# A change to a kernel

A Trainium2 kernel in raw Bass. Each change is traced through the code before it is run; then its result is given, and at the end why.

## The inputs

From the reference program:

~~~python
D_MODEL = 1024
BATCH = 1
SEQ = 256
DEPTH = 2
GRID_W = 64
CTX_LEN = 256
MIX_WIDTH = D_MODEL
A_WIDTH = MIX_WIDTH // 2
B_WIDTH = MIX_WIDTH - A_WIDTH
SHORT_CONV_W = 3
CONFORMER_CONV_W = 31
AB_IN = 3 * A_WIDTH + 2 * B_WIDTH
C_HEAD_DIM = 64
C_V_DIM = 2 * C_HEAD_DIM
C_HEADS = (MIX_WIDTH // 2) // C_V_DIM
C_QK = C_HEADS * 2 * C_HEAD_DIM
C_V = C_HEADS * C_V_DIM
HY_WIDTH = MIX_WIDTH - C_V
CD_IN = 2 * C_QK + C_V + 3 * HY_WIDTH
Q_BLOCK = 128
ROPE_THETA = 10000.0
HY_BANDS = 16
HY_EMB = 2 * HY_BANDS + 1
HY_ORDER = 64
HY_MIN_DECAY = math.log(1e-2) / 1.5
HY_MAX_DECAY = math.log(1e-2) / 0.3
N_EXPERTS = 16
EXPERT_FF = 1024
EC_CAPACITY = 2
NORM_EPS = 1e-6
SUBLN_EPS = 1e-5
NA_HEADS = 8
NA_HEAD_DIM = 64
NA_WIN_ROWS = 8
NA_WIN_COLS = 16
NA_QCOL_BLOCK = NA_WIN_COLS
NA_KCOL_BLOCK = 2 * NA_WIN_COLS
SW_HEADS = 8
SW_KV_HEADS = 2
SW_HEAD_DIM = 64
SW_WINDOW = 128
SW_BLOCK = 128
REL_BUCKETS = 32
REL_MAX_DIST = 128
D_FF = 2816
N_BRANCHES = 2
EPS = 1e-6
NEG = -1e30
def setup_inputs(seed=0):
    out = dict(first_inputs(seed))
    for name, value in second_inputs(seed + 1).items():
        if name != "x":
            out[name + "_2"] = value
    return out
def setup_inputs(seed=0):
    import zlib
    import numpy as np
    out = dict(_drawn_inputs(seed))
    spreads = {}
    factors = {'conv_b_bias': 7.278,
     'ln_b_g': 2.731,
     'ln_b_b': 8.0,
     'g_q': 4.969,
     'g_k': 5.701,
     'lam_q2': 8.0,
     'lam_k2': 6.277,
     'g_subln': 3.351,
     'hf_b1': 3.569,
     'hf_freq': 4.902,
     'hf_b2': 2.731,
     'mix_norm_2': 3.719,
     'b_gate_2': 8.0,
     'na_q_norm_2': 8.0,
     'na_k_norm_2': 8.0,
     'na_rpb_2': 4.141,
     'sw_q_norm_2': 8.0,
     'sw_k_norm_2': 8.0,
     'sw_sink_2': 8.0,
     't5_rel_table_2': 8.0}
    for name, (base, spread) in spreads.items():
        noise = np.random.default_rng([zlib.crc32(name.encode()), seed]).standard_normal(out[name].shape)
        drawn = base * np.exp(spread * noise) if base else spread * noise
        out[name] = jnp.asarray(drawn.astype(out[name].dtype))
    for name, factor in factors.items():
        out[name] = (out[name] * factor).astype(out[name].dtype)
    return out
~~~

## The kernel

This version passes the check below. Parts that the changes do not touch are left out, as marked.

~~~python
import math
import numpy as np
import concourse.bass as bass
from concourse import mybir
F32 = mybir.dt.float32
ACT = mybir.ActivationFunctionType
ALU = mybir.AluOpType
AX = mybir.AxisListType
P = 128
D = 1024
KB = D // P
T = 256
NS = 2
# ... lines 14 to 17 left out
NE, CAP = 16, 32
# ... lines 19 to 22 left out
GRID = 64
# ... lines 24 to 35 left out
    at, out = 0, {}
# ... lines 37 to 47 left out
KEPT, NKEPT = columns(("ident", P), ("ones", P), ("halves", P), ("rope_swap", P), ("slot_no", CAP))
# ... lines 49 to 79 left out
def kept_constants():
    halves = np.kron(np.eye(2), np.ones((DH, DH)))
# ... lines 82 to 85 left out
    return np.concatenate([np.eye(P), np.ones((P, P)), halves, swap, slot_no], axis=1).astype(np.float32)
# ... lines 87 to 98 left out
def middle_constants():
# ... lines 100 to 102 left out
    row, col = (tok // GRID).astype(f32), (tok % GRID).astype(f32)
    f = np.arange(P) % DH
    ang = np.where((f < 32)[:, None], row[None], col[None]).astype(f32) * inv[f % 16][:, None]
# ... lines 106 to 121 left out
class Signal:
    def __init__(self, nc, name, known, unit=1):
        self.name, self.unit, self.n = name, unit, 0
        self.sem = nc.alloc_semaphore(name)
        self.known, self.table = known.get(name), {}
    def up(self, key=None, steps=1):
        self.n += steps * self.unit
        if key is not None:
            assert key not in self.table, key
            self.table[key] = self.n
        return self.sem, steps * self.unit
    def at(self, key):
        return self.sem, 1 if self.known is None else self.known[key]
    def now(self):
        return self.sem, self.n
class Engine:
    def __init__(self, eng):
        self.eng, self.seen = eng, {}
    def wait_ge(self, sem, value):
        if value > self.seen.get(sem.name, 0):
            self.seen[sem.name] = value
            self.eng.wait_ge(sem, value)
class Box:
    pass
def chunk_plan(a):
    plan = []
    def add(name, src):
        plan.append((name, src, src.shape[0] // P))
# ... lines 150 to 158 stand in the diff
                for q in range(KB // 2):
                    rows = w[l, e, :, 2 * P * q:2 * P * (q + 1)] if (e, which) == (NE - 1, 2) else w[l, e, 2 * P * q:2 * P * (q + 1), :]
                    add(("expert", l, e, which, q), rows)
    column = lambda g, j: a["w_in_ab"][0][:, AW * AB_COLUMN[g] + P * j:AW * AB_COLUMN[g] + P * j + P]
    step = lambda kind, j: add(("in_ab", kind, j), np.concatenate([column(g, j) for g in AB_GROUPS[kind]], axis=1))
    for c in range(KB // 2):
        for h in range(2):
            add(("ada_columns", h, c), a["w_ada"][0, :, D * h + 256 * c:D * h + 256 * c + 256])
        if c < FIRST_STEPS:
            step(*AB_STEPS[c])
    for n, (kind, j) in enumerate(AB_STEPS):
        if n >= FIRST_STEPS:
            step(kind, j)
        for l, pair, q in AB_QUARTERS[n] if n >= FIRST_STEPS else []:
            ada_quarter(l, pair, q)
        if n == FIRST_STEPS - 1:
            for l, pair, q in sum(AB_QUARTERS[:FIRST_STEPS], []):
                ada_quarter(l, pair, q)
    for jp in dict.fromkeys(j // 2 for j in AB_OUT_ORDER):
# ... lines 178 to 194 stand in the diff
        for c in range(FB // 2):
            add(("gate", l, n, c), gate[:, 256 * c:256 * c + 256])
            add(("up", l, n, c), up[:, 256 * c:256 * c + 256])
        for c in range(FB // 2):
            add(("down", l, n, c), down[256 * c:256 * c + 256, :])
    for l in range(LAYERS):
        ffn(l, 1)
        for c in (0, 1, 2, 3, 6, 7, 8, 4, 5, *range(9, 17)):
            add(("in_2", l, c), a["w_in_2"][l][:, 256 * c:256 * c + 256])
        for n, w in (("na", a["w_branch_na_2"]), ("sw", a["w_branch_sw_2"])):
            for c in range(2):
                add(("branch", l, n, c), w[l][:, 512 * c:512 * c + 512])
        for c in range(KB // 2):
# ... lines 208 to 213 stand in the diff
_QUARTERS = [(l, pair, q) for l, pair in ((0, 1), (0, 2), (1, 0)) for q in range(KB // 2)]
AB_QUARTERS = [_QUARTERS[n:n + 1] for n in range(4)] + [_QUARTERS[n:n + 2] for n in range(4, 12, 2)]
CONVS = ((0, 0), (0, 1), (1, 0), (1, 1), (0, 2), (1, 2))
def conv_chunk(c, n):
    return 1536 + (512, 1024, 0)[n] + 256 * c
WEIGHT_SUMS = (4, 5)
PRODUCTS = ((0, 1, 2), (3, 4, 5))
FIRST_BANK, TURN_BANK = 6, 7
# ... lines 222 to 245 left out
def pack_stream(plan):
    out = np.empty((len(plan), P * SLOT), np.float32)
    for i, n in transfers(plan):
        to = out[i:i + n].reshape(P, n, SLOT)
        for c, (_, src, k) in enumerate(plan[i:i + n]):
            to[:, c] = src.reshape(k, P, -1).transpose(1, 0, 2).reshape(P, SLOT)
    return out.reshape(-1)
def memory(nc):
    M = Box()
# ... lines 255 to 265 left out
        at = top[0]
# ... lines 267 to 276 left out
    M.ring = [hold(f"ring{s}", 2 * SLOT) for s in range(SLOTS // 2)]
    M.H, M.U = hold("hidden", NS, KB, T), hold("normed", NS, KB, T)
    M.vec, M.kept = hold("vectors", NVEC), hold("kept", NKEPT)
    M.lvec = hold("layer_vectors", LAYERS, NLVEC)
    M.sinks = hold("sinks", LAYERS, SW_H)
    modulation = top[0]
    M.MOD = hold("modulation", 2, 6, KB, NS)
    M.FOLD = hold("folded_gains", 2, 2, KB, NS)
    M.small = hold("small", 256)
    M.cond = M.small.rearrange("p (k m) -> p k m", k=KB)
    M.eps = hold("epsilons", 2)
    arena = top[0]
    assert arena + 4 * ARENA <= nc.sbuf_usable_end
    M.banks = [nc.alloc_psum_tensor(f"bank{b}", [P, 512], F32) for b in range(8)]
    end1 = ARENA - NMIDDLE - 2048 - TT * 2 * T
    far = Carve(end1, ARENA)
    M.dft, M.HF = far("dft", TT, 2 * T), far("filter_freq", 4, AW)
    M.COS, M.SIN = far("cos", T), far("sin", T)
    at = far.at
    M.idft, M.htok = far("idft", 4, T), Carve(at, ARENA)("hf_taps", TT, AW)
    ab = M.ab = Box()
    c = Carve(0, end1)
    M.ada_row, M.ada_turned = c("ada_row", 512), c("ada_turned", 2, 32)
# ... lines 300 to 312 left out
    ab.ones = ab.mean[:, 0:P]
    ab.decay = ab.Y[:, JB:JB + TT, :]
    M.moe = []
    for l in range(2):
        m = Box()
        S = NS - l
        m.streams = tuple(range(S))
        n = 2 * S * KB * NE + 2 * S * NE + 16
        c = Carve(end1 - n, end1)
        m.WR, m.shift, m.groups = c(f"moe{l}_router", S, KB, 2, NE), c(f"moe{l}_shift", S * NE), c(f"moe{l}_groups", S * NE)
        m.root, m.rinv = c(f"moe{l}_root", 8), c(f"moe{l}_rinv", 8)
        m.U2T = (M.U if S == NS else M.U[:, 0:1]).rearrange("p s k t -> p (s k t)").rearrange("p (b d) -> p b d", d=D)
# ... lines 325 to 331 left out
        at = -(-third.at // 8) * 8
# ... lines 333 to 336 left out
        m.YG = (last if l else third)(f"moe{l}_results", S, D)
# ... lines 338 to 340 left out
        if l:
            m.ada_row, m.ada_turned = last("ada_late_row", 2 * P), last("ada_late_turned", 2 * 4 * NS)
        c = Carve(at, at + 2048)
        m.W0, m.W1, m.mask, m.cum, m.ones_row = (c(f"moe{l}_{n}", T) for n in ("top0", "top1", "mask", "cum", "ones"))
# ... lines 345 to 347 left out
    M.more_ring = {0: [[chunk("ring_filter_freq", end1 + TT * 2 * T), chunk("ring_pads", -(-low // 8) * 8)],
                       [chunk("ring_z", -(-low // 8) * 8 + SLOT), chunk("ring_filter", -(-high // 8) * 8)]],
                   1: [[put("ring_low", arena + 4 * n, 2 * SLOT)], [put("ring_high", arena + 4 * (n + 2 * SLOT), 2 * SLOT)],
                       [put("ring_far", arena + 4 * end1, 2 * SLOT)],
                       [M.H[:, 1].rearrange("p k t -> p (k t)"), M.U[:, 1].rearrange("p k t -> p (k t)")]]}
# ... lines 353 to 357 left out
    cd.Q, cd.K, cd.V = c("cd_q", HEADS, T), c("cd_k", HEADS, NS * T), c("cd_v", NS * TT, HEADS * P)
# ... lines 359 to 368 left out
    M.squares = {"moe0": ab.sq, "moe1": m.SG.rearrange("p (n t) -> p n t", n=2), "cd": cd.sq}
    cd.last_sq = [M.moe[0].SG, cd.sq[:, 1], cd.sq[:, 0]]
    M.squares_sum = {"moe0": ab.SG, "moe1": m.HT.rearrange("p a b -> p (a b)")[:, 0:T], "cd": cd.rinv}
# ... lines 372 to 399 left out
    y.sq = spare[:, 0:1024].rearrange("p (n t) -> p n t", n=2)
    y.sq8, y.sq8_heads = M.H[:, 1], heads[:, 0:KB * T].rearrange("p (n t) -> p n t", t=T)
    y.hid = spare[:, 0:512].rearrange("p (t n) -> p t n", t=TT)
    y.SC = [spare[:, 512 * n:512 * n + 512].rearrange("p (t k) -> p t k", t=TT) for n in range(2)]
    y.PT = [spare[:, 1024 + 512 * n:1536 + 512 * n].rearrange("p (k q) -> p k q", k=TT) for n in range(2)]
    y.t1 = [y.KA[:, 2 * n:2 * n + 2, :] for n in range(2)]
    y.g8, y.stats = [M.small[:, 2 * l:2 * l + 2] for l in range(LAYERS)], M.small[:, 16:16 + 16 * 8]
    y.rinv_t = M.small[:, 144:144 + TT]
# ... lines 408 to 415 stand in the diff
CD_FIRST = KB - 3
SHIFT_BANK = (3, 1)
ADA_BANKS = {(l, pair): (6, 7) for l, pair in ((0, 1), (0, 2), (1, 0))} | {(1, 1): (3, 4)}
SPECTRUM_BANK = {0: 2, 2: 3, 1: 0, 3: 1}
TIME_BANK = (6, 0, 1, 7)
SWAP_BANK = {"k": (6, 7, 6, 7), "q": (6, 7, 4, 5)}
def vec_of(M):
    def vec(name, i=0, n=1):
        at = VEC[name][0] + i
        return M.vec[:, at:at + n]
    return vec
def kept_of(M, name):
    at, n = KEPT[name]
# ... lines 429 to 431 left out
        at = LVEC[name][0] + i
# ... lines 433 to 446 left out
    S = Box()
    S.tensor = Signal(nc, "tensor_done", known)
    S.scalar = Signal(nc, "scalar_done", known)
    S.vector = Signal(nc, "vector_done", known)
    S.pool = Signal(nc, "pool_done", known)
    S.chunk = Signal(nc, "chunk_free", known)
    S.landed = [Signal(nc, f"landed{s}", known, 16) for s in range(SLOTS + 12)]
    S.into = {n: Signal(nc, f"in_{n}", known, 16) for n in
              ("vectors", "kept", "x", "ctx", "filter", "decay", "dft", "middle", "idft", "layers", "late", "sw_bias", "na_bias")}
    S.distance = Signal(nc, "out_distance", known, 16)
    S.sent = Signal(nc, "out_sent", known, 16)
    return S
class Ring:
    def __init__(self, plan, M, S):
        self.plan, self.S = plan, S
        self.index = {name: i for i, (name, _, _) in enumerate(plan)}
# ... lines 463 to 466 left out
        at = lambda *name: self.index[name] // 2
        come = self.come = [at("expert", 0, 0, 0, 0), at("expert", 1, 0, 0, 0) + 2]
        go = [at("expert", 0, NE // 2, 0, 0), at("gate", 0, 1, 0)]
        waiting, self.place, self.before = list(range(own)), {}, {}
        last = {}
        for p in range(-(-len(plan) // 2)):
# ... lines 473 to 479 left out
            self.place[p], self.before[p] = x, last.get(x)
# ... lines 481 to 483 left out
        at = i % 2
# ... lines 485 to 488 left out
        before = self.before[i // 2]
# ... lines 490 to 493 left out
    def tile(self, name):
        i = self.index[name]
        return self.slots(i, 1)[0][0].rearrange("p (k n) -> p k n", k=self.plan[i][2])
# ... lines 497 to 545 left out
def tensor_program(nc, M, S, ring):
    pe = Engine(nc.tensor)
    done, V, A, I = S.tensor, S.vector, S.scalar, S.into
    vec, bank = vec_of(M), M.banks
    ident, ones, halves, swap = (kept_of(M, n) for n in ("ident", "ones", "halves", "rope_swap"))
    U = M.U
    def mm(o, lhsT, rhs, start, stop):
        return nc.tensor.matmul(o, lhsT, rhs, start=start, stop=stop, skip_group_check=True)
    def turn(o, x):
        return nc.tensor.transpose(o, x, ident[0:x.shape[0], 0:x.shape[0]])
    def sum_of_squares(name, l, b, squares):
        pe.wait_ge(*V.at((name, l, "squares")))
        mm(bank[b][:, 0:T], ones, squares[:, 0, :], True, True).then_inc(*done.up((name, l, "sum")))
    def ada_columns(c):
        pe.wait_ge(*A.at("cond"))
# ... lines 561 to 565 left out
        for k in range(KB):
            for j in range(4):
                ins = mm(bank[6][32 * j:32 * j + 32, P * c:P * c + P], M.cond[:, k, :], tiles[j // 2][:, k, P * (j % 2):P * (j % 2) + P],
                         k == 0, k == KB - 1)
        ins.then_inc(*(done.up(("ada_column", c)) if c else ring.free(("ada_columns", 1, 0), 2)))
    def ada_columns_turn(c):
# ... lines 572 to 574 left out
        turn(bank[7][:, P * c:P * c + P], M.ada_row[:, P * c:P * c + P]).then_inc(*done.up(("ada_column_turned", c)))
    def ada_part(l, pair, q, used=None):
        if q == 0:
            pe.wait_ge(*A.at(("ada_row",) + ((l, pair - 1) if pair else (l - 1, 2)) if (l, pair) != (0, 1) else ("ada_column", KB // 2 - 1)))
        tiles = [ring.tile(("ada", l, pair, h, q)) for h in range(2)]
        for h in range(2):
            pe.wait_ge(*ring.landed(("ada", l, pair, h, q)))
        for kk in range(2):
            k = 2 * q + kk
            for j in range(4):
                ins = mm(bank[ADA_BANKS[l, pair][0]][32 * j:32 * j + 32, :], M.cond[:, k, :], tiles[j // 2][:, kk, 512 * (j % 2):512 * (j % 2) + 512],
                         k == 0, k == KB - 1)
                if used and (kk, j) == (0, 0):
                    ins.then_inc(*ring.free(*used))
        ins.then_inc(*ring.free(("ada", l, pair, 1, q), 2))
    def ada_turn(l, pair):
        pe.wait_ge(*A.at(("ada_row", l, pair)))
        for c in range(4):
            ins = turn(bank[ADA_BANKS[l, pair][1]][:, P * c:P * c + P], M.ada_row[:, P * c:P * c + P])
# ... lines 594 to 605 stand in the diff
        pe.wait_ge(*A.at(("section_row", sec)))
        for c in range(2):
            ins = turn(bank[b][:, at + P * c:at + P * c + P], row[:, P * c:P * c + P])
        ins.then_inc(*done.up(("section_turn", sec)))
    def filter_step(n):
        ab = M.ab
        if n < 2:
            w, x, rows = ((ab.fw1, ab.z, 33), (ab.fw2, ab.hid, 64))[n]
# ... lines 614 to 636 left out
    def square_sums_of(squares, S_, b, last):
        for t in range(TT):
            for i in range(S_):
                c = t * S_ + i
                ins = mm(bank[b][:, c:c + 1], squares[:, T * i + P * t:T * i + P * t + P], ones[:, 0:1], (c, last) == (0, False), last)
        return ins
    def square_sums(tag, S_, b):
        pe.wait_ge(*S.pool.at((tag, "squares", KB - 2)))
        square_sums_of(M.squares_sum[tag], S_, b, False)
        pe.wait_ge(*A.at((tag, "square", KB - 1)))
        square_sums_of(M.squares[tag][:, (KB - 1) % 2], S_, b, True).then_inc(*done.up((tag, "sum")))
    def route(l, tag, k):
        m, S_ = M.moe[l], NS - l
        if k == 0:
            pe.wait_ge(*V.at((f"moe{l}", "weights")))
            for kk in range(KB):
                ins = mm(bank[SHIFT_BANK[l]][:, 0:S_ * NE], ones, m.WR[:, :, kk, 1, :], kk == 0, kk == KB - 1)
            ins.then_inc(*done.up((f"moe{l}", "shift")))
        pe.wait_ge(*V.at((tag, "back", k)))
        together = 4 // S_
        if k % together == together - 1:
            for n in range(4):
                kk, i = k - k % together + n // S_, n % S_
                ins = mm(bank[0][32 * n:32 * n + 32, 0:T], m.WR[:, i, kk].rearrange("p w e -> p (w e)"), M.H[:, i, kk, :], kk < together, k == KB - 1)
            ins.then_inc(*done.up((f"moe{l}", "routed", k)))
        if k == KB - 1:
            square_sums(f"moe{l}", NS - l, 2)
            pe.wait_ge(*A.at((f"moe{l}", "logits")))
# ... lines 665 to 669 left out
        elif l == 0:
            pe.wait_ge(*A.at(("ada_turned", 1, 0)))
# ... lines 672 to 675 left out
    def project_back(l, tag, kind, rhs, w, order):
        for c in range(KB // 2):
# ... lines 678 to 680 left out
            for half in range(2):
                n = 2 * c + half
                b = BACK_BANKS[tag][n % 4]
                if n >= 4:
                    pe.wait_ge(*V.at((tag, "back", n - 4)))
                for i, k in enumerate(order):
                    if tag == "ab" and n == 0:
                        pe.wait_ge(*(A.at(("y_b", k - JB)) if k >= JB else V.at(("y_a", k))))
                    if tag == "cd" and n == 0:
                        pe.wait_ge(*V.at(("hyena_gated", k - HEADS) if k >= HEADS else ("attended", k)))
                    ins = mm(bank[b][:, 0:w], tile[:, k, P * half:P * half + P], rhs[:, k, :], i == 0, i == KB - 1)
# ... lines 692 to 697 stand in the diff
        pe.wait_ge(*V.at("pads_zero"))
        for n in range(6):
            ins = mm(bank[4][:, 0:T], ab.PB[:, 0, 0:P], ab.PA[:, 0, 0:T], n == 0, n == 5)
        ins.then_inc(*done.up("zeros"))
        pe.wait_ge(*V.at("ones"))
        for s in range(NS):
            for i in range(JB):
                pe.wait_ge(*(V if s else A).at(("ab", "square", s, i)))
                for half in range(2):
                    ins = mm(bank[5 - s][:, 0:T], ab.ones, ab.first_sq[:, s, i, T * half:T * half + T], (i, half) == (0, 0), (i, half) == (JB - 1, 1))
# ... lines 708 to 745 left out
        for n, (kind, j) in enumerate(AB_STEPS):
# ... lines 747 to 759 left out
            if n >= FIRST_STEPS - 1:
                for i, quarter in enumerate(AB_QUARTERS[n] if n >= FIRST_STEPS else sum(AB_QUARTERS[:FIRST_STEPS], [])):
                    ada_part(*quarter, (("ada_columns", 1, KB // 2 - 1), 4) if (n, i) == (FIRST_STEPS - 1, 0) else None)
        for n, j in enumerate(AB_OUT_ORDER):
# ... lines 764 to 767 left out
            if n == 0:
                ada_turn(*AB_PAIRS[len(AB_STEPS) - 1])
                pe.wait_ge(*S.pool.at(("ln_total", JB - 1)))
                mm(bank[4][:, :], ones, ab.sum, True, True).then_inc(*done.up("ln_mean"))
            if n == 1:
                pe.wait_ge(*V.at(("filter_taps", TT - 1)))
                pe.wait_ge(*S.pool.at(("ln_squares", JB - 1)))
                mm(bank[5][:, :], ones, ab.sum, True, True).then_inc(*done.up("ln_sum"))
        pe.wait_ge(*A.at("ln_root"))
        pe.wait_ge(*V.at(("centred", 0)))
        project_back(0, "ab", "out_ab", ab.Y, 512, (*range(JB, KB), *range(JB)))
    def moe(l):
        m, S_ = M.moe[l], NS - l
# ... lines 781 to 805 stand in the diff
            pe.wait_ge(*V.at((tag, "hot_w", g)))
            for i in range(S_):
                for t in range(TT):
                    ins = turn(bank[GATHER[0]][:, (2 * i + t) * P:(2 * i + t + 1) * P], m.OH[:, 2 * i + t, :])
            ins.then_inc(*done.up((tag, "scatter", g)))
        XE = m.XE
        GATE, UP, TURN, DOWN, OUT = 0, 1, 3, 4, 5
        GATHER = (2, 5, 6, 7)
        def gather(g, q):
# ... lines 815 to 827 left out
        def into(g, e, which, q):
# ... lines 829 to 833 left out
            for kk in range(2):
                k = 2 * q + kk
                pe.wait_ge(*(V if q % 2 else A).at((tag, "gathered", g, k)))
                for half in range(2):
                    ins = mm(bank[(GATE, UP)[which]][64 * half:64 * half + 64, :], XE[:, k, e, :], w[:, kk, 512 * half:512 * half + 512],
                             k == 0, k == KB - 1)
            ins.then_inc(*ring.free(name))
        def down(g, e, q):
# ... lines 842 to 844 left out
            for kk in range(2):
                k = 2 * q + kk
                half, c = divmod(k, 4)
                for oh in range(2):
                    ins = mm(bank[DOWN][64 * oh:64 * oh + 64, :], m.HT[:, c, 64 * half:64 * half + 64],
                             w[:, kk, 512 * oh:512 * oh + 512], k == 0, k == KB - 1)
# ... lines 851 to 871 left out
        for g in range(NE // EG):
            for e in range(EG):
# ... lines 874 to 892 left out
                if (l, g, e) == (0, 0, 0):
                    pe.wait_ge(*A.at(("ada_turned", 1, 1)))
# ... lines 895 to 920 left out
    def mixer_cd():
        cd = M.cd
        section_part(4, 0)
        pe.wait_ge(*S.pool.at(("cd", "squares", CD_FIRST - 1)))
        square_sums_of(M.squares_sum["cd"], NS, 0, False)
        section_part(4, 1)
        pe.wait_ge(*V.at(("cd", "squares")))
        square_sums_of(cd.last_sq[2], NS, 0, True).then_inc(*done.up(("cd", "sum")))
        section_part(4, 2)
        section_part(4, 3)
        pe.wait_ge(*V.at(("cd", "diagonal")))
        mm(bank[5][:, :], ones, flat(cd.diag), True, True).then_inc(*done.up(("cd", "rinv")))
# ... lines 933 to 955 left out
        for h in range(HEADS):
# ... lines 957 to 959 left out
            if h == 0:
                section_turn(4)
                pe.wait_ge(*V.at("lambda_products"))
                mm(bank[7][:, 0:2], ones, cd.lam[:, 0:2], True, True).then_inc(*done.up("lambda_sums"))
# ... lines 964 to 1022 left out
        def sub_sum(h):
            pe.wait_ge(*A.at(("sub_square", h)))
            mm(bank[5][:, T:2 * T], ones, cd.Y[:, h, :], True, True).then_inc(*done.up(("sub_sum", h)))
# ... lines 1026 to 1091 left out
    def layer(l, rest):
# ... lines 1093 to 1109 left out
        def ffn(n, squares, between=None):
# ... lines 1111 to 1158 left out
            def first_group(gate, up, first, x, z, w, s, t):
# ... lines 1160 to 1189 left out
                for tt in range(TT):
                    ins = mm(bank[TURN_BANK][:, tt:tt + 1], squares[:, 0, P * tt:P * tt + P], ones[:, 0:1], True, True)
# ... lines 1192 to 1223 left out
            for c in range(last):
# ... lines 1225 to 1228 left out
                for what, b in DOWN.items():
                    if c == 0:
                        key = {0: ("x", groups - 1), 1: ("z", groups - 1), 2: ("w", groups - 1)}.get(b, ("w", groups - 2))
# ... lines 1232 to 1262 left out
        before = None
# ... lines 1264 to 1402 left out
def scalar_program(nc, a, M, S, ring):
    act = Engine(nc.scalar)
    done, V, TE, I = S.scalar, S.vector, S.tensor, S.into
    vec, bank = vec_of(M), M.banks
# ... lines 1407 to 1412 left out
    def shifted(tag, l, n, streams):
        for k in range(KB):
            for s in streams:
                act.wait_ge(*V.at((tag, "scaled", k, s)))
                nc.scalar.activation(U[:, s, k, :], U[:, s, k, :], ACT.Identity,
                                     bias=M.MOD[:, l, 3 * n, k, s:s + 1]).then_inc(*done.up((tag, "normed", k, s)))
    def ada_row(l, pair):
        act.wait_ge(*S.chunk.at(("ada", l, pair, 1, KB // 2 - 1)))
        nc.scalar.copy(M.ada_row, bank[ADA_BANKS[l, pair][0]][:, :]).then_inc(*done.up(("ada_row", l, pair)))
    def ada_turned(l, pair):
        act.wait_ge(*TE.at(("ada_turn", l, pair)))
        if 3 * l + pair >= 2:
            act.wait_ge(*V.at(("ada",) + divmod(3 * l + pair - 2, 3)))
# ... lines 1426 to 1433 stand in the diff
        nc.scalar.copy(turned.rearrange("p (c j s) -> p c j s", c=2, j=4),
                       bank[b][:, at:at + 2 * P].rearrange("p (c j m) -> p c j m", c=2, j=4)[:, :, :, 0:NS]).then_inc(*done.up(("section_turned", sec)))
    def sine(n):
        ab = M.ab
        act.wait_ge(*V.at(("sine", n)))
        if n:
            act.wait_ge(*TE.at(("filter", 1)))
        nc.scalar.activation(ab.hid[0:64, :], ab.arg[0:64, :], ACT.Sin).then_inc(*done.up(("sine", n)))
    def filter_freq(f):
        act.wait_ge(*TE.at(("filter", 3, f)))
        nc.scalar.copy(M.HF[:, f, :], bank[5 + f % 2][:, :]).then_inc(*done.up(("filter_freq", f)))
    def mixer_ab():
# ... lines 1446 to 1453 left out
        nc.scalar.activation(M.cond[:, :, 0], vec("c", 0, KB), ACT.Silu).then_inc(*done.up())
        nc.scalar.activation(M.cond[:, :, 1], vec("c_ctx", 0, KB), ACT.Silu).then_inc(*done.up("cond"))
# ... lines 1456 to 1459 left out
        for s in range(NS):
            act.wait_ge(*TE.at(("ab", "sum", s)))
            root(("ab", "root", s), ab.rinv[:, s * T:s * T + T], bank[5 - s][:, 0:T], 1.0 / D, MAIN)
        turned = M.ada_turned[:, 0, :].rearrange("p (c j s) -> p c j s", c=KB // 2, j=4)
        for c in range(KB // 2):
            act.wait_ge(*(TE.at(("ada_column", c)) if c else S.chunk.at(("ada_columns", 1, 0))))
            nc.scalar.copy(M.ada_row[:, P * c:P * c + P], bank[6][:, P * c:P * c + P]).then_inc(*done.up(("ada_column", c)))
            act.wait_ge(*TE.at(("ada_column_turned", c)))
            nc.scalar.copy(turned[:, c], bank[7][:, P * c:P * c + P].rearrange("p (j m) -> p j m", j=4)[:, :, 0:NS]).then_inc(*done.up(("ada_column_turned", c)))
# ... lines 1469 to 1485 left out
        for n, (kind, j) in enumerate(AB_STEPS):
# ... lines 1487 to 1491 left out
            else:
                if j:
                    act.wait_ge(*V.at(("pad_a", j - 1)))
                nc.scalar.copy(ab.GI, bank[step_banks("conv", j)[0]][:, :]).then_inc(*done.up(("gate_in", j)))
            if FILTER_AFTER.get(n - 1, 2) < 2:
                sine(FILTER_AFTER[n - 1])
            if n - 1 in AB_PAIRS:
                ada_turned(*AB_PAIRS[n - 1])
            if n in AB_PAIRS:
                ada_row(*AB_PAIRS[n])
# ... lines 1502 to 1508 left out
        ada_turned(*AB_PAIRS[len(AB_STEPS) - 1])
# ... lines 1510 to 1513 left out
    def square(tag, k, streams):
        n = len(streams)
# ... lines 1516 to 1519 left out
        before = k - 3 if own else k - 2
# ... lines 1521 to 1523 left out
    def moe(l, before):
        m, S_ = M.moe[l], NS - l
        tag = f"moe{l}"
        def tokens(k):
            act.wait_ge(*TE.at((tag, "tokens", k)))
            nc.scalar.copy(m.U2T[:, :, P * k:P * k + P], bank[6 + k % 2][:, 0:2 * S_ * P].rearrange("p (b d) -> p b d", d=P)).then_inc(*done.up((tag, "tokens", k)))
        for k in range(KB):
            act.wait_ge(*V.at((before, "back", k)))
            square(tag, k, m.streams)
            if k == KB - 1:
                act.wait_ge(*TE.at((tag, "routed", k)))
                nc.scalar.copy(m.logits, bank[0][:, 0:T]).then_inc(*done.up((tag, "logits")))
# ... lines 1536 to 1538 left out
        root((tag, "root"), m.root[:, 0:TT * S_], bank[2][:, 0:TT * S_], 1.0 / D, MAIN)
# ... lines 1540 to 1542 left out
        if l == 0:
            ada_row(1, 1)
        else:
            section_row(5)
            section_turned(5)
        def scatter(g):
            act.wait_ge(*TE.at((tag, "scatter", g)))
            nc.scalar.copy(m.SW, bank[2][:, 0:S_ * T]).then_inc(*done.up((tag, "scatter", g)))
        def last_down():
# ... lines 1552 to 1554 left out
            for q in range(KB // 2):
                act.wait_ge(*S.chunk.at(("expert", l, NE - 1, 2, q)))
                for i in range(S_):
                    ins = nc.scalar.copy(m.YG[CAP * e:CAP * e + CAP, i, 2 * P * q:2 * P * q + P], bank[4 - q % 2][CAP * i:CAP * i + CAP, 0:P])
# ... lines 1559 to 1563 left out
        for g in range(NE // EG):
# ... lines 1565 to 1572 left out
            for e in range(EG):
# ... lines 1574 to 1577 left out
                if (l, g, e) == (0, 0, 0):
                    ada_turned(1, 1)
# ... lines 1580 to 1585 left out
                for i in range(S_):
                    ins = nc.scalar.copy(m.YG[CAP * e:CAP * e + CAP, i, 0:512], bank[4][CAP * i:CAP * i + CAP, :])
# ... lines 1588 to 1594 left out
    def mixer_cd():
# ... lines 1596 to 1600 left out
        root(("cd", "root"), cd.root, bank[0][:, 0:NS * TT], 1.0 / D, MAIN)
        shifted("cd", 1, 0, (0, 1))
        section_row(4)
        def copy_head(what, h, dst, n):
            act.wait_ge(*(S.chunk.at(("in_cd", (512 if what == "k" else 0) + 256 * (h // 2))) if h % 2 else TE.at((what, "product", h))))
            nc.scalar.copy(dst[:, h, :], bank[h][:, 0:n]).then_inc(*done.up((what, "copied", h)))
# ... lines 1607 to 1619 left out
        act.wait_ge(*V.at(("ada", 1, 2)))
# ... lines 1621 to 1627 left out
        def short_conv(c, n):
# ... lines 1629 to 1631 left out
            nc.scalar.copy(cd.pad[:, :, 1:T + 1], bank[6 + i % 2][:, :].rearrange("p (c t) -> p c t", c=2)).then_inc(*done.up(("conv", c, n)))
# ... lines 1633 to 1637 left out
        def turned(h, qt):
# ... lines 1639 to 1641 left out
            nc.scalar.copy(cd.PT[:, :, P * qt:P * qt + P], bank[4][:, :].rearrange("p (k q) -> p k q", k=4)).then_inc(*done.up(("turned", h, qt)))
# ... lines 1643 to 1648 left out
        def product_turned():
            for t in range(TT):
                act.wait_ge(*TE.at(("product_t", t)))
                nc.scalar.copy(cd.UT[:, t, :], bank[t][:, :]).then_inc(*done.up(("product_t", t)))
# ... lines 1653 to 1679 left out
    def layer(l):
# ... lines 1681 to 1690 left out
        def ffn(n):
            tag = f"ffn{n}"
            groups = FB // 2
            def turned(c):
                act.wait_ge(*TE.at((tag, l, "turned", c)))
                nc.scalar.copy(flat(y.HID[:, 2 * c:2 * c + 2, :]), bank[TURN_BANK][:, :]).then_inc(*done.up((tag, l, "hidden", c)))
            for c in range(groups):
# ... lines 1698 to 1700 left out
                nc.scalar.copy(y.first, bank[first_bank(c)][:, 0:T]).then_inc(*done.up((tag, l, "first", c)))
                if c == 0:
                    act.wait_ge(*TE.at((tag, l, "sum")))
                    root((tag, l, "root"), y.rinv_t, bank[TURN_BANK][:, 0:TT], 1.0 / D, MAIN)
                if (l, n, c) == (0, 1, 3):
                    act.wait_ge(*TE.at("distance"))
                    nc.scalar.copy(y.dist[0:SW_H, :], bank[TURN_BANK][0:SW_H, :]).then_inc(*done.up("distance"))
# ... lines 1708 to 1718 left out
            nc.scalar.copy(y.back[0], bank[DOWN["A11 B11"]][:, :]).then_inc(*done.up((tag, l, "back")))
# ... lines 1720 to 1723 left out
        root(("mix", l, "root"), y.rinv, bank[7][:, 0:T], 1.0 / D, MAIN)
# ... lines 1725 to 1753 left out
        def turned(m):
            for i in range(2):
# ... lines 1756 to 1758 left out
                nc.scalar.copy(reversed_queries(flat(y.PT[i])), bank[2 + i][:, :].rearrange("p (n q) -> p n q", q=P)).then_inc(*done.up(("turned_2", l, m, i)))
        def values(m):
            act.wait_ge(*TE.at(("values_2", l, m)))
            nc.scalar.copy(y.OUT2[:, m, :], bank[6][:, 0:T]).then_inc(*done.up(("out_2", l, m)))
# ... lines 1763 to 1780 left out
def vector_program(nc, M, S, ring):
    dve = Engine(nc.vector)
    done, A, TE, I = S.vector, S.scalar, S.tensor, S.into
    v = nc.vector
    vec, bank = vec_of(M), M.banks
    H, U = M.H, M.U
    def scaled(tag, l, n, streams, rinv):
        for k in range(KB):
            for i, s in enumerate(streams):
# ... lines 1790 to 1795 left out
    def ada(l, pair):
        turned = turned_of(M, l, pair)
        dve.wait_ge(*A.at(("ada_turned", l, pair)))
        for j in range(4):
            sec, k = 2 * pair + j // 2, 4 * (j % 2)
            bias = vec("b_ada", (l * 6 + sec) * KB + k, 4).rearrange("p (k o) -> p k o", o=1).broadcast_to([P, 4, NS])
            ins = v.tensor_tensor(M.MOD[:, l, sec, k:k + 4, :], turned[:, :, j, :], bias, ALU.add)
            ins.then_inc(*done.up(("ada", l, pair) if j == 3 else None))
    def section(sec):
        turned = section_of(M, sec)[3].rearrange("p (c j s) -> p j c s", c=2, j=4)
        dve.wait_ge(*A.at(("section_turned", sec)))
        bias = vec("b_ada", (6 + sec) * KB, KB).rearrange("p (j c o) -> p j c o", c=2, o=1).broadcast_to([P, 4, 2, NS])
        to = M.MOD[:, 1, sec].rearrange("p (j c) s -> p j c s", c=2)
        v.tensor_tensor(to, turned, bias, ALU.add).then_inc(*done.up(("ada", 1, 2) if sec == 4 else ("ada_late",)))
    def fold(l, n):
        g = vec("g_ffn" if n else "g_mix", l * KB, KB)
        dve.wait_ge(*done.at(("ada", l, 2 if n else 0)))
# ... lines 1813 to 1837 left out
            t = n - 2
            dve.wait_ge(*I["decay"].at("all"))
            dve.wait_ge(*TE.at(("filter", 2, t)))
            v.tensor_tensor(M.htok[:, t, :], bank[5][:, :], ab.decay[:, t, :], ALU.mult).then_inc(*done.up(("filter_taps", t)))
    def back(tag, kind, l, streams):
        for n in range(KB):
            c, half = divmod(n, 2)
            dve.wait_ge(*(S.chunk.at((kind, c)) if half else TE.at((tag, "back", n))))
            for i, s in enumerate(streams):
# ... lines 1847 to 1852 stand in the diff
        v.memset(M.eps[:, 1:2], SUB_EPS).then_inc(*done.up("eps"))
        v.memset(M.cond, 0.0).then_inc(*done.up("cond_zero"))
        v.memset(ab.PA, 0.0).then_inc(*done.up())
        v.memset(ab.PB, 0.0).then_inc(*done.up("pads_zero"))
        v.memset(ab.ones, 1.0).then_inc(*done.up("ones"))
        dve.wait_ge(*I["ctx"].at("all"))
        for i in range(JB):
            x = flat(H[:, 1, 2 * i:2 * i + 2, :])
            v.tensor_tensor(ab.first_sq[:, 1, i, :], x, x, ALU.mult).then_inc(*done.up(("ab", "square", 1, i)))
# ... lines 1862 to 1867 left out
        turned = M.ada_turned[:, 0, :].rearrange("p (c h k s) -> p c h k s", c=KB // 2, h=2, k=2)
        bias = vec("b_ada", 0, 2 * KB).rearrange("p (h k o) -> p h k o", h=2, o=1)
        for c in range(KB // 2):
# ... lines 1871 to 1875 left out
            v.tensor_tensor(M.MOD[:, 0, 0:2, ks, :], turned[:, c], bias[:, :, ks, :].broadcast_to([P, 2, 2, NS]),
                            ALU.add).then_inc(*done.up(("ada", 0, 0) if c == KB // 2 - 1 else None))
# ... lines 1878 to 1913 left out
        for n, (kind, j) in enumerate(AB_STEPS):
# ... lines 1915 to 1923 left out
            if n - 1 in AB_PAIRS:
                ada(*AB_PAIRS[n - 1])
# ... lines 1926 to 1939 left out
        ada(*AB_PAIRS[len(AB_STEPS) - 1])
# ... lines 1941 to 1945 left out
    def router_weights(l):
# ... lines 1947 to 1949 left out
        one = m.groups.rearrange("p (s e) -> p s e", s=len(m.streams))
# ... lines 1951 to 1954 left out
                v.tensor_tensor(one, one if g > 1 else rows[:, 0:1], rows[:, g:g + 1], ALU.add).then_inc(*done.up((f"moe{l}", "groups") if g == 3 else None))
                dve.wait_ge(*done.now())
        for s in m.streams:
            for n, x in enumerate((M.FOLD[:, l, 1, :, s], M.MOD[:, l, 3, :, s])):
                x = x.rearrange("p (k o) -> p k o", o=1).broadcast_to([P, KB, NE])
                last = (s, n) == (m.streams[-1], 1)
                v.tensor_tensor(m.WR[:, s, :, n, :], w, x, ALU.mult).then_inc(*done.up((f"moe{l}", "weights") if last else None))
    def moe(l):
# ... lines 1963 to 1970 stand in the diff
        spread = lambda x: x.rearrange("p (a o) -> p a o", o=1).broadcast_to([P, TT * S_, NE])
        rinv = m.rinv[:, 0:TT * S_]
        dve.wait_ge(*A.at((tag, "root")))
        v.reciprocal(rinv, m.root[:, 0:TT * S_]).then_inc(*done.up())
        dve.wait_ge(*done.now())
        dve.wait_ge(*TE.at((tag, "logits")))
        v.tensor_tensor(m.tmp, logits, spread(rinv), ALU.mult).then_inc(*done.up())
        dve.wait_ge(*done.now())
        by_token = m.tmp.rearrange("p (t s) e -> p t (s e)", t=TT)
        v.tensor_tensor(by_token, by_token, wide(m.shift, TT), ALU.add).then_inc(*done.up())
# ... lines 1981 to 1992 left out
        for _ in range(CAP // 8):
            dve.wait_ge(*done.now())
            v.max(m.m8[0:R, :], src[0:R, :]).then_inc(*done.up())
            dve.wait_ge(*done.now())
            v.match_replace(dst[0:R, :], m.m8[0:R, :], src[0:R, :], -1.0).then_inc(*done.up())
            src, dst, spare = dst, spare, dst
        dve.wait_ge(*done.now())
        v.tensor_scalar(m.mask[0:R, :], src[0:R, :], 0.0, None, ALU.is_lt).then_inc(*done.up())
        dve.wait_ge(*done.now())
        v.tensor_tensor_scan(m.cum[0:R, :], m.ones_row[0:R, :], m.mask[0:R, :], 0.0, ALU.mult, ALU.add).then_inc(*done.up())
        dve.wait_ge(*done.now())
        v.tensor_tensor(m.cum[0:R, :], m.cum[0:R, :], m.mask[0:R, :], ALU.mult).then_inc(*done.up((tag, "slots")))
        dve.wait_ge(*TE.at((tag, "slots")))
        v.tensor_copy(m.POS.rearrange("p t r -> p (t r)"), bank[4][:, 0:TT * R]).then_inc(*done.up((tag, "places")))
# ... lines 2007 to 2047 left out
        def out(g, n):
# ... lines 2049 to 2051 left out
            for i, s in enumerate(m.streams):
# ... lines 2053 to 2057 left out
        for g in range(NE // EG):
            gathered(g)
            hot_weighted(g)
            if g == 0:
                section(5) if l else ada(1, 1)
# ... lines 2063 to 2230 left out
        at = LVEC[name + "_norm"][0]
# ... lines 2232 to 2234 left out
        at = LVEC[name + "_norm"][0] + 4 * half
# ... lines 2236 to 2246 left out
    def layer(l):
# ... lines 2248 to 2265 left out
        def ffn(n):
# ... lines 2267 to 2280 left out
            def pair(b):
                return bank[b][:, :].rearrange("p (n t) -> p n t", n=2)
            def first_sums(c):
# ... lines 2284 to 2287 left out
                v.tensor_tensor(y.C1, pair(PRODUCTS[c % 2][0]), wide(y.first, 2), ALU.add).then_inc(*done.up((tag, l, "x", c)))
            def more_sums(c):
# ... lines 2290 to 2294 left out
                v.tensor_tensor(y.C2, pair(b), wide(y.C1[:, 1, :], 2), ALU.add).then_inc(*done.up())
                dve.wait_ge(*done.now())
                v.tensor_tensor(y.C22, y.C2[:, 0, :], bank[b][:, T:2 * T], ALU.add).then_inc(*done.up((tag, l, "z", c)))
            def last_sums(c):
                dve.wait_ge(*S.chunk.at(("up", l, n, c)))
                dve.wait_ge(*done.now())
                v.tensor_tensor(y.C2, y.C2, pair(PRODUCTS[c % 2][2]), ALU.add).then_inc(*done.up((tag, l, "w", c)))
# ... lines 2302 to 2375 left out
            def add(to, x, what, key=None):
                w = product_of(what)
                dve.wait_ge(*done.now())
                v.tensor_tensor(to, x, w, ALU.add).then_inc(*done.up(key))
# ... lines 2380 to 2517 left out
    done, V, A, TE, I = S.pool, S.vector, S.scalar, S.tensor, S.into
# ... lines 2519 to 2529 left out
        gate, up, tw = ring.tile(("gate", l, n, 0)), ring.tile(("up", l, n, 0)), y.TW[0]
# ... lines 2531 to 2582 left out
    M, S = memory(nc), signals(nc, known)
    ring = Ring(plan, M, S)
# ... lines 2585 to 2604 left out
def kernel(**inputs):
# ... lines 2606 to 2608 left out
    def build(known):
# ... lines 2610 to 2612 left out
        out = nc.dram_tensor("out", (D, T), F32, kind="ExternalOutput").ap()
        return nc, program(nc, args, out, plan, known)
    _, known = build({})
    nc, _ = build(known)
    r = run_bass_kernel_spmd(nc, [{f"in_{n}": v for n, v in arrays.items()}], core_ids=[0])
    return np.ascontiguousarray(r.results[0]["out"].T)[None]
~~~

## The check

Each version is built for the chip and then run in the instruction-level simulator with its race detector on. The run must end, and the outputs must be finite and agree with the reference within bounds. A version can fail by a data race, a semaphore race, a deadlock, NaN or inf, wrong values, a read of memory that it has not written, or a refusal by the build. The simulator fills memory that was never written with NaN and refuses most reads of bytes that still belong to an earlier tile. The race detector takes semaphore waits and drains, with what follows from them, as order. Queue order serves between TensorE's matmuls and transposes, except in the row-tile case below; on another engine it does not order a compute instruction's write after an earlier compute instruction's read, whatever the distance. It also counts as data races, when nothing orders them, two engines on one PSUM bank and 32-partition quadrant, reads included; two matmuls from different row tiles of one tiling mode into one bank and quadrant; and two Pool instructions in which different Q7 cores both read or both write the same 16 partitions, the cores being counted from each operand's start partition. A wait on an engine's compute instruction covers its earlier compute instructions. Most reads of SBUF or PSUM bytes last written under another tensor's name are refused, padding included.

## Change 1, to the kernel above

~~~diff
--- before.py
+++ after.py
@@ -150,9 +150,6 @@
     def ada_quarter(l, pair, q):
         for h in range(2):
             add(("ada", l, pair, h, q), a["w_ada"][l, 2 * P * q:2 * P * (q + 1), D * (2 * pair + h):D * (2 * pair + h + 1)])
-    def ada(l, pair):
-        for q in range(KB // 2):
-            ada_quarter(l, pair, q)
     def experts(l):
         for e in range(NE):
             for which, w in enumerate((a["w_gate"], a["w_up"], a["w_down"])):
@@ -178,17 +175,23 @@
         add(("in_ab", "out", jp), np.concatenate([column("gate_out", 2 * jp + jj) for jj in range(2)], axis=1))
     for c in range(KB // 2):
         add(("out_ab", c), a["w_out_ab"][0][:, 256 * c:256 * c + 256])
-    ada(1, 1)
-    def ada_section(l, sec):
-        for q in range(KB // 2):
-            add(("ada_section", l, sec, q), a["w_ada"][l, 2 * P * q:2 * P * (q + 1), D * sec:D * sec + D])
+        for q in LATE_QUARTERS.get(c, ()):
+            ada_quarter(1, 1, q)
+    def ada_section_quarter(l, sec, q):
+        add(("ada_section", l, sec, q), a["w_ada"][l, 2 * P * q:2 * P * (q + 1), D * sec:D * sec + D])
+    for q in WINDOW_QUARTERS:
+        ada_quarter(1, 1, q)
     experts(0)
-    ada_section(1, 4)
+    for q in range(KB // 2):
+        ada_section_quarter(1, 4, q)
     for c0 in (512, 768, 0, 256, 1024, 1280, *(conv_chunk(*x) for x in CONVS)):
         add(("in_cd", c0), a["w_in_cd"][0][:, c0:c0 + 256])
     for c in range(KB // 2):
         add(("out_cd", c), a["w_out_cd"][0][:, 256 * c:256 * c + 256])
-    ada_section(1, 5)
+        for q in LATE_QUARTERS.get(c, ()):
+            ada_section_quarter(1, 5, q)
+    for q in WINDOW_QUARTERS:
+        ada_section_quarter(1, 5, q)
     experts(1)
     def ffn(l, n):
         gate, up, down = (a[f"ffn{n}_w_{x}_2"][l] for x in ("gate", "up", "down"))
@@ -208,6 +211,7 @@
             add(("out_2", l, c), a["w_out_2"][l][:, 256 * c:256 * c + 256])
         ffn(l, 2)
     return plan
+LATE_QUARTERS, WINDOW_QUARTERS = {1: (0, 1)}, (2, 3)
 AB_GROUPS = {"glu": ("glu_g", "glu_a"), "conv": ("gate_in", "val")}
 AB_STEPS = (("glu", 0), ("conv", 0), ("glu", 1), ("glu", 2), ("conv", 1), ("glu", 3), ("conv", 2), ("conv", 3))
 FIRST_STEPS = 2
@@ -408,8 +412,8 @@
     return M
 def section_of(M, sec):
     if sec == 4:
-        return 2, (3, 0), M.ada_row[:, 0:2 * P], M.ada_turned[:, 1, 0:8 * NS]
-    return 3, (3, 2 * P), M.moe[1].ada_row, M.moe[1].ada_turned
+        return (2, 0), (3, 0), M.ada_row[:, 0:2 * P], M.ada_turned[:, 1, 0:8 * NS]
+    return (1, T), (3, 2 * P), M.moe[1].ada_row, M.moe[1].ada_turned
 def turned_of(M, l, pair):
     return M.ada_turned[:, (3 * l + pair) % 2, :].rearrange("p (c j s) -> p c j s", c=4, j=4)
 BACK_BANKS = {"ab": (4, 5, 1, 2), "cd": (2, 3, 4, 5)}
@@ -594,12 +598,12 @@
         ins.then_inc(*done.up(("ada_turn", l, pair)))
     def section_part(sec, q):
         name = ("ada_section", 1, sec, q)
-        tile, b = ring.tile(name), section_of(M, sec)[0]
+        tile, (b, at) = ring.tile(name), section_of(M, sec)[0]
         pe.wait_ge(*ring.landed(name))
         for kk in range(2):
             k = 2 * q + kk
             for j in range(4):
-                ins = mm(bank[b][32 * j:32 * j + 32, 0:2 * P], M.cond[:, k, :], tile[:, kk, 2 * P * j:2 * P * j + 2 * P], k == 0, k == KB - 1)
+                ins = mm(bank[b][32 * j:32 * j + 32, at:at + 2 * P], M.cond[:, k, :], tile[:, kk, 2 * P * j:2 * P * j + 2 * P], k == 0, k == KB - 1)
         ins.then_inc(*ring.free(name))
     def section_turn(sec):
         _, (b, at), row, _ = section_of(M, sec)
@@ -692,6 +696,9 @@
                     if n and i == KB // 2:
                         route(l, tag, n - 1)
                 ins.then_inc(*(ring.free(name) if half else done.up((tag, "back", n))))
+            for q in LATE_QUARTERS.get(c, ()):
+                pe.wait_ge(*V.at((f"moe{l}", "shift")))
+                section_part(5, q) if l else ada_part(1, 1, q)
         route(l, tag, KB - 1)
     def mixer_ab():
         ab = M.ab
@@ -781,25 +788,21 @@
         R = S_ * NE
         tag = f"moe{l}"
         if l == 0:
-            pe.wait_ge(*V.at((tag, "shift")))
-            ada_part(1, 1, 0)
+            ada_part(1, 1, 2)
         pe.wait_ge(*V.at((tag, "affinity")))
         for t in range(TT):
             ins = turn(bank[5][0:R, P * t:P * t + P], m.AF[:, t, :])
         ins.then_inc(*done.up((tag, "affinity")))
         if l == 0:
-            ada_part(1, 1, 1)
-            ada_part(1, 1, 2)
+            ada_part(1, 1, 3)
         else:
-            for q in range(KB // 2):
+            for q in WINDOW_QUARTERS:
                 section_part(5, q)
         pe.wait_ge(*V.at((tag, "slots")))
         for t in range(TT):
             ins = turn(bank[4][:, R * t:R * t + R], m.cum[0:R, P * t:P * t + P])
         ins.then_inc(*done.up((tag, "slots")))
-        if l == 0:
-            ada_part(1, 1, 3)
-        else:
+        if l:
             section_turn(5)
         pe.wait_ge(*A.at((tag, "tokens", KB - 1)))
         def scatter(g):
@@ -1426,8 +1429,8 @@
         nc.scalar.copy(turned_of(M, l, pair), bank[ADA_BANKS[l, pair][1]][:, :].rearrange("p (c j m) -> p c j m", c=4, j=4)[:, :, :, 0:NS]).then_inc(*done.up(("ada_turned", l, pair)))
     def section_row(sec):
         act.wait_ge(*S.chunk.at(("ada_section", 1, sec, KB // 2 - 1)))
-        b, _, row, _ = section_of(M, sec)
-        nc.scalar.copy(row, bank[b][:, 0:2 * P]).then_inc(*done.up(("section_row", sec)))
+        (b, at), _, row, _ = section_of(M, sec)
+        nc.scalar.copy(row, bank[b][:, at:at + 2 * P]).then_inc(*done.up(("section_row", sec)))
     def section_turned(sec):
         act.wait_ge(*TE.at(("section_turn", sec)))
         _, (b, at), _, turned = section_of(M, sec)
@@ -1847,6 +1850,9 @@
                 ins = v.scalar_tensor_tensor(out=H[:, s, n, :], in0=bank[BACK_BANKS[tag][n % 4]][:, i * T:i * T + T], scalar=M.MOD[:, l, 2, n, s:s + 1],
                                              in1=H[:, s, n, :], op0=ALU.mult, op1=ALU.add)
                 ins.then_inc(*done.up((tag, "back", n) if s == streams[-1] else None))
+            if n == 1:
+                dve.wait_ge(*TE.at((f"moe{l}", "shift")))
+                v.tensor_copy(M.moe[l].shift, bank[SHIFT_BANK[l]][:, 0:len(streams) * NE]).then_inc(*done.up((f"moe{l}", "shift")))
     def mixer_ab():
         ab = M.ab
         v.memset(M.eps[:, 0:1], EPS).then_inc(*done.up())
@@ -1963,8 +1969,6 @@
         m, S_ = M.moe[l], NS - l
         R = S_ * NE
         tag = f"moe{l}"
-        dve.wait_ge(*TE.at((tag, "shift")))
-        v.tensor_copy(m.shift, bank[SHIFT_BANK[l]][:, 0:R]).then_inc(*done.up((tag, "shift")))
         v.memset(m.ones_row, 1.0).then_inc(*done.up())
         logits = bank[4][:, 0:TT * S_ * NE].rearrange("p (a e) -> p a e", e=NE)
         af = m.AF.rearrange("p t (s e) -> p (t s) e", e=NE)
~~~

### Trace

Step 1. The diff, hunk by hunk.
- `chunk_plan`: the helpers `ada` and `ada_section` go. Quarters 0 and 1 of ada (1,1) and of section 5 move between output chunks 1 and 2; quarters 2 and 3 follow chunk 3.
- New constants: `LATE_QUARTERS = {1: (0, 1)}`, `WINDOW_QUARTERS = (2, 3)`.
- `section_of`: the first entry becomes (bank, offset). Section 4 is bank 2 at 0; section 5 moves from bank 3 to bank 1 at T = 256.
- `section_part` and `section_row` take that offset.
- `project_back`: after c = 1 it waits for the vector `shift` and runs two quarters.
- Tensor `moe`: the shift wait goes, and only quarters 2 and 3 remain.
- Vector `back`: the shift copy comes after n = 1; it leaves vector `moe`.

Step 2. Does the stream order still match consumption? Chunks before `out_ab`: 8 ada columns, 8 steps, 12 quarters of 2 = 24, and 2 output chunks, so 42. The new order is out_ab 0 at 42, out_ab 1 at 43, q0 at 44-45, q1 at 46-47, out_ab 2 and 3 at 48-49, q2 at 50-51, q3 at 52-53, with experts at 54 as before. The tensor engine frees out_ab 0, 1 at n = 1, 3, then `ring.free(("ada", l, pair, 1, q), 2)` twice, then out_ab 2, 3, then q2 and q3 in `moe`. That is the plan's order, and the pairs i // 2 stay aligned.
For layer 1: 54 + 192 + 4 + 12 = 262 for out_cd 0; out 0, 1 at 262-263, section q0, q1 at 264-265, out 2, 3 at 266-267, q2, q3 at 268-269, experts at 270. Each section quarter frees one. The counts agree, and `come` and `go`, indexed by experts and gates, do not move. The loader's own lines are left out.

Step 3. Can the new waits close a cycle? Layer 0, tensor side: n = 0 signals back 0. At n = 1, i = 4, `route(l, tag, 0)` waits for `weights`, issues the shift matmul, then waits for vector back 0. After n = 1, chunk out_ab 0 is freed. Vector side: back 0 needs tensor back 0; back 1 needs chunk 0; then `dve.wait_ge(*TE.at((f"moe{l}", "shift")))` needs a matmul issued before that free. The copy needs nothing later. The tensor engine meets its shift wait only after n = 3, whose `route(..., 2)` already waits for vector back 2, which follows the copy on that queue.
Could `weights` lie behind `back` on the vector queue? Its call is left out, but back 1 needs chunk 0, which the tensor engine frees only after `route` 0 has waited for `weights`. The working kernel must therefore place it earlier. Layer 1 has the same shape. No cycle.

Step 4. Bank 3 in layer 0. Shift occupies columns 0:32 on all partitions. `ada_part(1, 1, 0)` starts with `k == 0` as start, which by the Trainium skill's PSUM page clears the written bits of the whole bank in each quadrant written. Is shift still needed there? The tensor engine has waited for `V.at(("moe0", "shift"))`, signalled by the copy itself, so both the overwrite and the bank access are ordered.
Does anything break the sum between q1 and q3? Back banks are (4, 5, 1, 2), routed goes to bank 0, the square sums to 2, logits are read from 4, tokens from 6 and 7, affinity is in 5. Shift is written only at k == 0, before. Bank 3 keeps its partial sum through n = 4 to 7. The few lines of `route` after the logits wait are left out; the readers' banks shown are 4, 6 and 7.
q3 now precedes the slot turns, which use bank 4. `ada_row(1, 1)` waits for chunk ("ada", 1, 1, 1, 3), so it still reads after the last quarter.

Step 5. The q == 0 wait in `ada_part` asks for `("ada_row", 1, 0)`. The tensor engine already met it in `ada_turn(*AB_PAIRS[len(AB_STEPS) - 1])` if that pair is (1, 0), the last of the listed quarters. Scalar issues this row within the step loop, before the output stage. It cannot depend on project_back.

Step 6. Bank 1 in layer 1. Section 5 writes columns 256:512, 32j partitions, in bank 1; that fits 512 columns. The old bank 3 would have met back banks (2, 3, 4, 5), bank 1 does not. Shift there sits in columns 0:16 and is copied before the start flag. Could an earlier reader of bank 1, such as `product_turned` or the time bank, still be active? The shift matmul has already written bank 1 in all four quadrants at n = 1, and project_back first waited for every `hyena_gated` and `attended` key. The section follows on the tensor queue.
Later users: `UP` is bank 1 in the experts. Ahead of it, `section_turn(5)` waits for `A.at(("section_row", 5))`, the scalar read of bank 1. The sum is evacuated before UP overwrites. Between q1 and q2, banks shown are 0, 2, 4, 5, 6, 7. The turn goes to bank 3 at 256, after the vector has read back 5 from it (`route` 7 waits for back 7).

Step 7. Row tiles: `M.cond[:, k, :]` spans all 128 partitions, so every ada and section matmul in these banks uses full rows; only column tiles differ. There is no row-tile conflict. Cond itself was read later still in the old order, so its bytes are live.

Step 8. The shift buffer. Does writing it during `back` hit live bytes? It is carved between `m.WR` and `m.groups`, 32 words (16 for layer 1); `router_weights` fills both neighbours beforehand. Any large older buffer across the gap would also lie under one of them. Its name is `M.moe[l].shift`, the reader is `wide(m.shift, TT)`. Width `len(streams) * NE`: 2 x 16 = 32 for layer 0. The layer-1 call is left out, but its one-stream width matches w = T and S = 1, giving 16. VectorE may read PSUM and write SBUF.
The same-engine read: `dve.wait_ge(*done.now())` stands between the tmp product and the shift addition, covering the earlier copy.

Step 9. Removed waits. Vector `moe` loses the wait for tensor shift ahead of `v.memset(m.ones_row, 1.0)`. `back` has since waited for chunk out_ab 3, later on the tensor queue, so the memset has at least the old cover. Tensor `moe` loses the shift wait, which came after back 7 on the vector queue; `route` 7 waits for back 7, and the next foreign bank is used only after `affinity`. An unseen user of the shift key as a later marker cannot be excluded.

Step 10. Names: `section_turn`, `section_turned` and vector `section` take entries 1, 2 and 3 of the tuple, unchanged; both users of entry 0 unpack the pair. The module constants are defined before any call. Key ("moe0", "shift") is raised once per engine.

Step 11. No fault followed from the printed lines. The riskiest access is the start of ada and section sums in the bank that holds shift, closed by `pe.wait_ge(*V.at((f"moe{l}", "shift")))`. The forecast is a pass, with left-out loader lines as the remaining doubt.

Verdict before the run: it passes the check (chance of passing: 87 in 100).

### Result

The version passed the check. It also gave the right result on a Trainium2 chip.

## Why change 1 passed

A near version failed with a data race:

~~~text
PsumBankConflict: PSUM bank conflict (core 0): PE WRITE(bank0) and the earlier DVE READ(bank0) both use PSUM bank 0, partitions 0-31, and nothing orders them: the earlier instruction is DVE instruction #254 and engine PE is only synchronized with DVE instructions through #253.
Prior Instruction I-10510 : DVE TensorCopy out=[dt.float32@moe0_shift_91_set:[[32, 128], [1, 32]]] in=[dt.float32@bank0_set+256:[[512, 128], [1, 32]]]  update:S[vector_done]++1
[cut]
~~~

From that version to this one:

~~~diff
--- before.py
+++ after.py
@@ -419,5 +419,5 @@
 BACK_BANKS = {"ab": (4, 5, 1, 2), "cd": (2, 3, 4, 5)}
 CD_FIRST = KB - 3
-SHIFT_AT = ((0, T), (1, 0))
+SHIFT_BANK = (3, 1)
 ADA_BANKS = {(l, pair): (6, 7) for l, pair in ((0, 1), (0, 2), (1, 0))} | {(1, 1): (3, 4)}
 SPECTRUM_BANK = {0: 2, 2: 3, 1: 0, 3: 1}
@@ -654,7 +654,6 @@
         if k == 0:
             pe.wait_ge(*V.at((f"moe{l}", "weights")))
-            b, at = SHIFT_AT[l]
             for kk in range(KB):
-                ins = mm(bank[b][:, at:at + S_ * NE], ones, m.WR[:, :, kk, 1, :], kk == 0, kk == KB - 1)
+                ins = mm(bank[SHIFT_BANK[l]][:, 0:S_ * NE], ones, m.WR[:, :, kk, 1, :], kk == 0, kk == KB - 1)
             ins.then_inc(*done.up((f"moe{l}", "shift")))
         pe.wait_ge(*V.at((tag, "back", k)))
@@ -699,4 +698,5 @@
                 ins.then_inc(*(ring.free(name) if half else done.up((tag, "back", n))))
             for q in LATE_QUARTERS.get(c, ()):
+                pe.wait_ge(*V.at((f"moe{l}", "shift")))
                 section_part(5, q) if l else ada_part(1, 1, q)
         route(l, tag, KB - 1)
@@ -1851,4 +1851,7 @@
                                              in1=H[:, s, n, :], op0=ALU.mult, op1=ALU.add)
                 ins.then_inc(*done.up((tag, "back", n) if s == streams[-1] else None))
+            if n == 1:
+                dve.wait_ge(*TE.at((f"moe{l}", "shift")))
+                v.tensor_copy(M.moe[l].shift, bank[SHIFT_BANK[l]][:, 0:len(streams) * NE]).then_inc(*done.up((f"moe{l}", "shift")))
     def mixer_ab():
         ab = M.ab
@@ -1967,7 +1970,4 @@
         R = S_ * NE
         tag = f"moe{l}"
-        dve.wait_ge(*TE.at((tag, "shift")))
-        b, at = SHIFT_AT[l]
-        v.tensor_copy(m.shift, bank[b][:, at:at + R]).then_inc(*done.up((tag, "shift")))
         v.memset(m.ones_row, 1.0).then_inc(*done.up())
         logits = bank[4][:, 0:TT * S_ * NE].rearrange("p (a e) -> p a e", e=NE)
~~~

The easiest place to break is the PSUM bank that holds the shift sums. In the near version `SHIFT_AT = ((0, T), (1, 0))` put layer 0's sums in bank 0, and vector `moe` copied them only after all of `back`. The message names that copy, DVE #254, reading bank 0, while the tensor engine was ordered only through #253. The unnamed PE write is likely the last routed matmul into `bank[0]`: `route` 7 waits for back 7, likely #253, the instruction just before the copy. Separate columns do not help, since the check's rule, and the Trainium skill's PSUM page, go by bank and quadrant.

Here `SHIFT_BANK = (3, 1)` keeps the sums out of bank 0, and `if n == 1:` moves the copy ahead of back 2. Before quarter 0 starts its own sum in that bank, the tensor engine has met `pe.wait_ge(*V.at((f"moe{l}", "shift")))`. The `route` call for k = 2, made at n = 3, had already waited for back 2, which follows the copy on the vector queue, so that wait already gives the order. Removing only the explicit wait is not run.

The trace in hindsight. The forecast was right; steps 3, 4 and 6 decide it: copy after back 1, then the shift wait, then the new sums in banks 3 and 1.
One count is false. Step 6 says "Between q1 and q2, banks shown are 0, 2, 4, 5, 6, 7"; back 5 of `cd` falls there and uses bank 3, so the set is 0, 2, 3, 4, 5, 6, 7. Bank 1 is still absent, so the conclusion stands.
The result settles for the checker the doubts on left-out lines: the loader (step 2), where the weights are made (step 3), the few lines of `route` (step 4), the `AB_PAIRS` entry (step 5), the bytes under `shift` and its layer-1 call (step 8), and unseen users of the shift key (step 9).

To carry over. When matmul sums are started earlier or moved to another PSUM bank, check for each bank that the earlier reader's copy is covered by a wait the tensor engine meets before its next write there, even into other columns; a wait on the vector instruction just before the copy does not cover it.
